# A change to a kernel

A Trainium2 kernel in Tile. Each change is traced through the code before it is run; then its result is given, and at the end why.

## The inputs

From the reference program:

~~~python
D_MODEL = 1024
BATCH = 1
SEQ = 1024
DEPTH = 2
GRID_W = 64
CTX_LEN = 256
EPS = 1e-6
POOL_WINDOWS = (2, 4, 8, 16)
POOL_GROUPS = len(POOL_WINDOWS)
POOL_GROUP_DIM = D_MODEL // 8
POOL_WIDTH = POOL_GROUPS * POOL_GROUP_DIM
SGU_HEADS = 4
SGU_HEAD_DIM = D_MODEL // 8
SGU_WIDTH = SGU_HEADS * SGU_HEAD_DIM
CHUNK = 128
AB_IN = 2 * POOL_WIDTH + 3 * SGU_WIDTH
AB_MIX = POOL_WIDTH + SGU_WIDTH
FNET_HEADS = 4
FNET_HEAD_DIM = D_MODEL // 8
FNET_WIDTH = FNET_HEADS * FNET_HEAD_DIM
MLA_HEADS = 8
QK_NOPE = 64
QK_ROPE = 32
V_DIM = 64
Q_LORA = D_MODEL // 4
KV_LORA = D_MODEL // 8
MLA_WIDTH = MLA_HEADS * V_DIM
CD_IN = 2 * FNET_WIDTH + Q_LORA + KV_LORA + QK_ROPE + MLA_WIDTH
CD_MIX = FNET_WIDTH + MLA_WIDTH
ROPE_AXIS = QK_ROPE // 2
ROPE_BASE = 10000.0
Q_BLOCK = 128
ALPHA = (2 * DEPTH) ** 0.25
BETA = (8 * DEPTH) ** -0.25
N_EVEN = (DEPTH + 1) // 2
N_ODD = DEPTH // 2
kernel_name = "hybrid_pool_sgu_fnet_mla_diffusion_block"
~~~

The reference program's inputs, by name, type and shape:

~~~text
x: float32 [1, 1024, 1024]
c: float32 [1, 1024]
ctx: float32 [1, 256, 1024]
c_ctx: float32 [1024]
ab_w_mod: float32 [1, 1024, 3072]
ab_b_mod: float32 [1, 3072]
ab_w_in: float32 [1, 1024, 2560]
ab_pool_w: float32 [1, 4, 128, 128]
ab_pool_scale: float32 [1, 512]
ab_sgu_w: float32 [1, 4, 128, 128]
ab_sgu_b: float32 [1, 4, 128]
ab_w_out: float32 [1, 1024, 1024]
ab_ln_g: float32 [1, 1024]
ab_ln_b: float32 [1, 1024]
cd_w_mod: float32 [1, 1024, 3072]
cd_b_mod: float32 [1, 3072]
cd_w_in: float32 [1, 1024, 1952]
cd_fnet_w: float32 [1, 512, 512]
cd_q_norm: float32 [1, 256]
cd_kv_norm: float32 [1, 128]
cd_w_q_up: float32 [1, 256, 768]
cd_w_kv_up: float32 [1, 128, 1024]
cd_w_out: float32 [1, 1024, 1024]
cd_ln_g: float32 [1, 1024]
cd_ln_b: float32 [1, 1024]
~~~

## The kernel

This version passes the check below. Parts that the changes do not touch are left out, as marked.

~~~python
import math
from contextlib import ExitStack
import numpy as np
import concourse.bass as bass
import concourse.tile as tile
from concourse import mybir
from concourse.masks import make_identity
F32 = mybir.dt.float32
F32R = mybir.dt.float32r
AF = mybir.ActivationFunctionType
ALU = mybir.AluOpType
AX = mybir.AxisListType
PSUM = bass.MemoryType.PSUM
DRAM = bass.MemoryType.DRAM
P = 128
D = 1024
S = 1024
C = 256
T = S + C
NT = T // P
NL = S // P
KT = D // P
# ... lines 23 to 25 left out
HEADS = 8
ROPE = 32
NOPE = 64
VD = 64
DK = NOPE + ROPE
SCALE = DK ** -0.5
GRID_W = 64
R_C, R_PS, R_G0, R_B0, R_BM0, R_BM1, R_QN, R_KN, R_ALL = 0, 16, 20, 28, 36, 60, 84, 86, 87
def _f(ap):
    return ap.bitcast(F32)
# ... lines 36 to 40 left out
def _body(nc, tc, A, ctx):
    def pool(name, bufs=1, side=None, space=None, stack=ctx):
        kw = {}
        if side:
            kw["side"] = side
        if space is not None:
            kw["space"] = space
        return stack.enter_context(tc.tile_pool(name=name, bufs=bufs, reuse_waits="tile", **kw))
    psums, st_ps = [], [ExitStack()]
    psums.append(pool("psum", space=PSUM, stack=st_ps[0]))
    def next_psum(name):
        st_ps[0].close()
# ... lines 53 to 67 stand in the diff
        return psums[-1].tile(list(shape), F32, tag="tr", name=name, bufs=TR[len(psums)])
    wp = pool("wp", bufs=2)
    keep = pool("keep")
    dram = pool("dram", space=DRAM)
    xn_d = dram.tile([S, D], F32, name="xn_d")
    ident = con.tile([P, P], F32, name="ident")
    make_identity(nc, ident)
# ... lines 75 to 78 left out
    def pin(ins):
        return tc.keep_in_program_order(ins)
    def split(dH, dL, src, h="v", l="p", ordered=False):
        keep = pin if ordered else (lambda ins: ins)
        keep(nc.vector.tensor_copy(dH, src) if h == "v" else nc.scalar.copy(dH, src))
        keep((nc.gpsimd if l == "p" else nc.vector).tensor_sub(dL, src, _f(dH)))
    class Weights:
        def __init__(self):
            self.order, self.state = [], {}
        def add(self, name, src, nk, n, dst=None, eng=None):
            self.order.append(name)
            self.state[name] = dict(src=src, nk=nk, n=n, dst=dst, eng=eng, todo=None)
        def fetch(self, name, lag=0.0, step=3.0, dst=None, ahead=2):
            w = self.state[name]
            if w["todo"] is not None:
                return
            nk, n = w["nk"], w["n"]
            if dst is None:
                h = wp.tile([P, 2048], F32R, tag="wH", name="wH_" + name)
                l = wp.tile([P, 2048], F32R, tag="wL", name="wL_" + name)
# ... lines 99 to 102 left out
            w["hl"], w["todo"] = (h, l), []
            per = max(1, min(nk, 1024 // n))
            eng = w["eng"] or ("v", "p")
            for i, k0 in enumerate(range(0, nk, per)):
                kk = min(per, nk - k0)
                def step_fn(i=i, k0=k0, kk=kk):
                    split(h[:, k0:k0 + kk, :], l[:, k0:k0 + kk, :], w["raw"][i], eng[0], eng[1], name in ("fi1", "wk", "ga1"))
                def dma_fn(i=i, k0=k0, kk=kk):
                    raw = wp.tile([P, 1024], F32, tag="raw", name=f"raw_{name}_{k0}", bufs=3)
                    rv = raw[:, :kk * n].rearrange("p (k n) -> p k n", k=kk)
                    nc.sync.dma_start(out=rv, in_=w["src"][:, k0:k0 + kk, :])
                    w.setdefault("raw", {})[i] = rv
                w["todo"].append([dma_fn, step_fn, 0])
            for i, it in enumerate(w["todo"]):
                if i < ahead:
                    self._go(it, 1)
                defer(lag + i * step, lambda it=it, i=i: (self._go(it, 2), i + 2 < len(w["todo"]) and
                                                         self._go(w["todo"][i + 2], 1)))
        @staticmethod
        def _go(it, upto):
            while it[2] < upto:
                it[it[2]]()
                it[2] += 1
        def step(self, name, i):
            self._go(self.state[name]["todo"][i], 2)
# ... lines 128 to 135 left out
    W = Weights()
    def w_cols(w, c0, n):
        return w[:, c0:c0 + n].rearrange("(k p) n -> p k n", p=P)
    clock = [0.0]
# ... lines 140 to 143 left out
        queue.sort(key=lambda q: q[0])
    def tick(upto=None):
        if busy[0]:
            return
        busy[0] = True
        while queue and queue[0][0] <= (clock[0] if upto is None else upto):
            queue.pop(0)[1]()
        busy[0] = False
    def flush():
        tick(1e18)
    def spread(fns, dt, lag=0.0):
# ... lines 155 to 169 left out
    def rsqrt(sp, v, n, name, bias=EPS, keep=lambda ins: ins):
# ... lines 171 to 174 left out
        keep(nc.vector.tensor_scalar(e, v, 1.0, bias, op0=ALU.mult, op1=ALU.add))
# ... lines 176 to 203 left out
    def ps_0(name, shape=(P, 512), tag="md"):
        return psums[-1].tile(list(shape), F32, tag=tag, name=name, bufs=1)
# ... lines 206 to 213 left out
        for _ in range(n):
# ... lines 215 to 218 left out
    SEG = ((0, 512), (512, 512), (1024, 256))
    PASS = tuple((k, k + 1) for k in range(KT))
# ... lines 221 to 235 left out
    at = ((0, 0), (0, 1), (0, 2), (1, 0), (1, 1), (2, 0), (2, 1), (1, 2))
    xT = [S567[i][:, j * T:(j + 1) * T] for i, j in at]
    def fill(p, sg):
        cnd = 0 if sg < 2 else 1
        a0, n = SEG[sg]
        x = xT[p][:, a0:a0 + n]
        hi = tok(h0, K0, 0, p, a0, n)
        bias, scale = mod0[:, p, cnd:cnd + 1], mod0[:, 8 + p, cnd:cnd + 1]
        pin(nc.scalar.activation(hi, x, AF.Identity, bias=bias, scale=scale))
        pin(nc.gpsimd.tensor_scalar(x, x, scale, bias, op0=ALU.mult, op1=ALU.add))
    def low(p, sg):
        a0, n = SEG[sg]
        hi, lo = (tok(h0, K0, a, p, a0, n) for a in (0, 1))
        pin(nc.vector.tensor_sub(lo, xT[p][:, a0:a0 + n], _f(hi)))
# ... lines 250 to 260 left out
        for a0, n in ((0, 512), (512, 768)):
# ... lines 262 to 273 left out
    def mods_turn(p):
        pj = ps_0(f"pj{p}", (P, 4, 4, 32))
        k0, k1 = PASS[p]
# ... lines 277 to 279 left out
        pin(nc.vector.tensor_reduce(out=msum[:, :n], in_=pj[:, :n, :, 0:2].rearrange("p j g c -> p j c g"), axis=AX.X, op=ALU.add))
# ... lines 281 to 285 left out
    def products(p, u):
        sg, j_ = UNITS[u]
        a0, nt = SEG[sg]
# ... lines 289 to 337 left out
    def build_block(xs, sc_of, sh_of, b, name):
        def step(kp):
            pt = ps_tr(f"pt{name}_{kp}", (P, 2, 256))
# ... lines 341 to 358 left out
    def t_group(wh, wl, hs, at_, evac, segs=(0, 1, 2)):
        for sg in segs:
            a0, n = SEG[sg]
# ... lines 362 to 369 left out
    def half_mm(ps, lhsT, w, hf):
        for k in range(4):
            kk = 4 * hf + k
# ... lines 373 to 399 left out
        W.add(nm, w_cols(w0, c0, 256), KT, 256, eng=("s", "v"))
# ... lines 401 to 407 left out
    def weighted(w, c0, cnds, acc, name, done):
        def step(k):
            raw = wp.tile([P, 1024], F32, tag="raw", name=f"rawm{name}{k}", bufs=3)
            nc.sync.dma_start(out=raw, in_=w[k * P:(k + 1) * P, c0:c0 + 1024])
            def add():
                for i, cn in enumerate(cnds):
                    s = scv[:, cn, k:k + 1]
                    for q in range(2):
                        c = slice(q * 512, (q + 1) * 512)
                        o = acc(i, c)
                        if k == 0:
                            pin(nc.vector.tensor_scalar(o, raw[:, c], s, None, op0=ALU.mult))
                        elif i == 0 or k % 2 == 0:
                            pin(nc.vector.scalar_tensor_tensor(o, raw[:, c], s, o, op0=ALU.mult, op1=ALU.add))
                        else:
                            tmp = hp.tile([P, 512], F32, tag="h32", name="tmp", bufs=2)
                            nc.scalar.activation(tmp, raw[:, c], AF.Copy, scale=s)
                            nc.gpsimd.tensor_add(o, o, tmp)
                if k == KT - 1:
                    defer(8.0, lambda: done(acc))
# ... lines 428 to 456 left out
            def turn():
                pt = ps_tr("ps_t2", (P, 4, 4, 32))
                for j in range(4):
                    nc.tensor.transpose(pt[:, j].rearrange("p g c -> p (g c)"), row[:, j * P:(j + 1) * P], ident)
                clock[0] += 0.44
                defer(1.0, lambda: mod_add(q, pt))
# ... lines 463 to 485 left out
    PADW = 8 + S + 8 + C + 8
# ... lines 487 to 491 left out
            nx = pp.tile([P, PADW], F32, tag="S", name=f"S{g}{lv}", bufs=2)
# ... lines 493 to 498 left out
        for q, e0 in enumerate((8, S, 8 + S + 8, 8 + S + C)):
# ... lines 500 to 512 left out
        ps = ps_tr("ps_p")
        mm3(ps[:, :n], [(pwH[:, g * P:(g + 1) * P], pwL[:, g * P:(g + 1) * P], dH[:, :n], dL[:, :n])])
        y, pv, sc = y_of(sg, g), ps[:, :n].rearrange("p (t c) -> p t c", c=P), cols[:, R_PS + g:R_PS + g + 1]
# ... lines 516 to 523 left out
    for ch in (1, 0):
# ... lines 525 to 531 left out
        def ev_a(sg, j, ps, pads=pads):
# ... lines 533 to 544 left out
        def ev_ga(sg, j, ps, ch=ch):
            g = 2 * ch + j
            y, pv, n = y_of(sg, g), ps.rearrange("p (t c) -> p t c", c=P), SEG[sg][1]
# ... lines 548 to 605 left out
        def ev_u(sg, j, ps, ch=ch):
# ... lines 607 to 617 left out
    for ch in range(2):
        wh, wl = W.use(f"gb{ch}")
        def ev_g(sg, j, ps, ch=ch):
# ... lines 621 to 624 left out
        if ch == 1:
            wo = [None]
            for n in (1, 2):
                hl = slot(keep, n - 1, [P, 2, 2048], F32R, f"wo{n}")
# ... lines 629 to 650 left out
    def y_mm(ps, yhl, n, c=slice(0, 512)):
# ... lines 652 to 667 left out
        nc.scalar.activation(r, r, AF.Identity, bias=nb, scale=rs)
# ... lines 669 to 681 left out
    ps_of = {}
# ... lines 683 to 718 left out
    st_k = ExitStack()
    cH = slot(keep, 0, [P, 4096], F32R, "cH")
    keep2 = pool("keep2", stack=st_k)
    cL = keep2.tile([P, 2 * S + T], F32R, name="cL")
# ... lines 723 to 733 left out
    def c_turn(t, z):
        lat = t < NL
        js = range(0 if lat else 2, 3)
        pt = ps_tr("pt_c", (P, 3, P))
# ... lines 738 to 752 left out
        ps = ps_mm("ps_c")
# ... lines 754 to 778 left out
    X = slot(var, 7, [P, NL, 512], F32, "X")
# ... lines 780 to 787 left out
    dg = slot(keep, 1, [P, 4, S], F32, "dg")
# ... lines 789 to 799 left out
    for hd in range(4):
        defer(8.0 + 6.0 * hd, lambda hd=hd: fold_x(hd))
    for hd in range(2):
# ... lines 803 to 812 left out
    for hd in (2, 3):
# ... lines 814 to 818 left out
    def stage1_odd(hd):
        xh = xh_of[hd]
        po = ps_mm("po")
        mm3(po, [(xh[:, 0, 4 + i], xh[:, 1, 4 + i], k1H[:, i, :], k1L[:, i, :]) for i in range(4)])
        po3 = po.rearrange("p (v n) -> p v n", v=2)
        odd = [d[:, :, 0:256] for d in uv_of(hd)]
        nc.scalar.copy(odd[0], po3)
        nc.vector.tensor_sub(odd[1], po3, _f(odd[0]))
    def stage1_even(hd):
        xh = xh_of[hd]
        pe = ps_mm("pe")
# ... lines 830 to 833 left out
        even = [d[:, :, 256:512].rearrange("p v (a n) -> p v a n", a=2) for d in uv_of(hd)]
# ... lines 835 to 837 left out
        nc.scalar.copy(even[0], pe4)
        for v in range(2):
            nc.vector.tensor_sub(even[1][:, v], pe4[:, v], _f(even[0][:, v]))
        for i in range(2):
            pin(nc.gpsimd.tensor_scalar(uv[hd // 2][:, hd % 2, i, 768:769], u5[:, 0:1], 0.0, 0.0, op0=ALU.mult, op1=ALU.mult))
# ... lines 843 to 845 left out
    def stage2(hd, u5r):
        uvh = uv[hd // 2][:, hd % 2]
        cs = lambda hl, v: (k2H, k2L)[hl][:, 4, v * P:(v + 1) * P]
        pP = ps_tr("pP")
        pQ = ps_tr("pQ")
        p5 = ps_tr("p5", (P, 2))
# ... lines 852 to 854 left out
        qs = fp.tile([P, 512], F32, tag=("xpp", "qs")[hd % 2], name="qs")
        nc.scalar.copy(qs, pQ)
        def rows():
            yt = YT[hd // 2][:, hd % 2]
            y = yb[:, hd % 2, 0]
            nc.vector.tensor_sub(y[:, 1:512:2], pP[:, 0:256], qs[:, 0:256])
            nc.vector.tensor_sub(y[:, 0:512:4], pP[:, 256:384], qs[:, 256:384])
            nc.vector.tensor_sub(y[:, 2:512:4], pP[:, 384:512], qs[:, 384:512])
# ... lines 863 to 865 left out
            nc.vector.tensor_add(y[:, 511:0:-2], pP[:, 0:256], qs[:, 0:256])
            nc.vector.tensor_add(y[:, 508:0:-4], pP[:, 257:384], qs[:, 257:384])
            nc.vector.tensor_add(y[:, 510:0:-4], pP[:, 384:512], qs[:, 384:512])
            split(yt[:, 0, 512:S], yt[:, 1, 512:S], y, "s", "v")
        return rows
    for hd in range(4):
# ... lines 872 to 874 left out
    tick()
    mid, rows, yb = {}, {}, None
    for step in ("E0", "E1", "S0", "E2", "Y0", "S1", "E3", "Y1", "S2", "Y2", "S3", "Y3"):
        hd = int(step[1])
        if step[0] == "E":
            mid[hd] = stage1_even(hd)
            yb = yb or fp.tile([P, 2, 2, 512], F32, tag="xh0", name="yb")
        elif step[0] == "S":
            rows[hd] = stage2(hd, mid[hd])
# ... lines 884 to 889 stand in the diff
    def stage3(ps, ot, q, ii):
        s = slice(q * 512, (q + 1) * 512)
        for i in ii:
            yt = YT[i // 2][:, i % 2, :, s]
            for n, (a, b) in enumerate(((fwH, 0), (fwH, 1), (fwL, 0))):
                mm = nc.tensor.matmul(ps, lhsT=a[:, i, ot * P:(ot + 1) * P], rhs=yt[:, b], start=(i == 0 and n == 0),
                                      stop=(i == 3 and n == 2))
                if (ot, q) == units[-1]:
                    pin(mm)
            clock[0] += 0.64
            tick()
    def stage3_gate(ps, ot, q):
        s = slice(q * 512, (q + 1) * 512)
        mul = nc.vector.tensor_mul(fg[:, ot, s], ps, fg[:, ot, s])
        if (ot, q) == units[-1]:
            pin(mul)
    krp = wp.tile([P, 1024], F32, tag="raw", name="krp", bufs=3)[:, :NT * DK].rearrange("p (t d) -> p t d", d=DK)
    pin(nc.gpsimd.memset(krp[:, :, 0:NOPE], 0.0))
    pin(nc.gpsimd.tensor_copy(krp[:, :, NOPE:DK], krn))
# ... lines 909 to 987 stand in the diff
    st3.close()
    st_var.close()
    st5 = ExitStack()
    st_f = ExitStack()
    qp = pool("qp", side="right", stack=st_f)
    ap_ = pool("ap", side="right", stack=st5)
    tab = pool("keep3", stack=st_k).tile([P, S], F32, name="tab")
    nc.sync.dma_start(out=tab[NOPE:DK], in_=A["ropeT"][:, 0, :])
    nc.sync.dma_start(out=tab[DK:P], in_=A["ropeT"][:, 1, :])
    kT = []
    for i in range(2):
        kt = ap_.tile([DK, 2, T], F32R, name=f"kT{i}")
        kT.append([kt[:, :, a0:a0 + n] for a0, n in SEG])
    kT.append([wp.tile([P, 2, n], F32R, tag="raw", name=f"kT2_{a0}", bufs=3)[:DK] for a0, n in SEG])
    ckH = cH[:, 2 * S:2 * S + T]
    ckL = cL[:, 2 * S:2 * S + T]
    kr32 = ap_.tile([P, T], F32, tag="p32", name="kr32", bufs=5)
    for b_, (a0, n) in enumerate(SEG):
        for kt in kT[:2]:
            nc.scalar.copy(kt[b_][NOPE:DK, 0], pt_k[b_][NOPE:DK, :n])
        nc.scalar.copy(kr32[NOPE:DK, a0:a0 + n], pt_k[b_][NOPE:DK, :n])
        for kt in kT[:2]:
# ... lines 1010 to 1029 stand in the diff
        if pr != 2:
# ... lines 1031 to 1128 stand in the diff
        for i, src in enumerate((fg, dg)):
            k = slice(4 * i, 4 * i + 4)
# ... lines 1131 to 1161 stand in the diff
            hl = slot(keep, 0, [P, 2, 2048], F32R, "wz2")
            z2.extend((hl[:, 0], hl[:, 1]))
        W.fetch(f"z{n}", 1e9, dst=z2)
    def z_step(i):
        w = W.state[f"z{i // 4}"]
        if i == 12:
            w["hl"] = [qp.tile([P, 2048], F32R, tag="qT", name=f"wz3{c_}", bufs=2).rearrange("p (k n) -> p k n", k=4)
                       for c_ in "HL"]
        r, k = i % 4 // 2, i % 4
        split(w["hl"][0][:, k:k + 1], w["hl"][1][:, k:k + 1], w["raw"][r][:, k - 2 * r:k - 2 * r + 1], "s", "p", True)
        if k % 2:
            w["todo"][r][2] = 2
# ... lines 1174 to 1217 stand in the diff
    fin = pool("fin", stack=st_f)
    gate1 = fin.tile([P, D], F32, name="gate1")
    nc.sync.dma_start(out=gate1, in_=gate1_d.partition_broadcast(P))
    vec = {}
    for nm in ("ab_ln_g", "ab_ln_b", "cd_ln_g", "cd_ln_b"):
        vec[nm] = fin.tile([P, D], F32, name="v_" + nm)
        nc.sync.dma_start(out=vec[nm], in_=A[nm].partition_broadcast(P))
    def z_row(t):
        xt = fin.tile([P, D], F32, tag="xt", name=f"xf{t}", bufs=2)
        nc.sync.dma_start(out=xt, in_=xn_d[t * P:(t + 1) * P, :])
        nc.gpsimd.tensor_mul(xt, xt, vec["ab_ln_g"])
        nc.gpsimd.tensor_add(xt, xt, vec["ab_ln_b"])
        return xt
# ... lines 1231 to 1236 stand in the diff
        nc.vector.bn_stats(bs[:, i, :], ps)
    for t in range(NL):
        last = t == NL - 1
        parts = 4 if last else 2
        wd = D // parts
        r = fin.tile([P, D], F32, tag="r", name=f"rz{t}", bufs=2)
        bs = fin.tile([P, 4, 6], F32, tag="bs", name=f"bz{t}", bufs=2)
        pss = []
# ... lines 1245 to 1251 stand in the diff
            z_residual(bs, pss[q], slice(q * wd, (q + 1) * wd), xr[t], q)
        if t + 2 < NL:
            yz[t + 2] = z_split(t + 2, fin)
            xr[t + 2] = z_row(t + 2)
        mv = fin.tile([P, 2], F32, tag="mvz", name="mvz", bufs=2)
        nc.vector.bn_aggr(mv, bs[:, :parts].rearrange("p a b -> p (a b)"))
        if last:
            nm = fin.tile([P, 1], F32, name="nm")
            nc.vector.tensor_scalar(nm, mv[:, 0:1], -1.0, None, op0=ALU.mult)
        rs = rsqrt(fin, mv[:, 1:2], 1, f"z{t}")
        rows = []
        for q, ps in enumerate(pss):
            c = slice(q * wd, (q + 1) * wd)
            if last and q > 1:
                nc.scalar.activation(r[:, c], ps, AF.Identity, bias=nm, scale=1.0)
                nc.gpsimd.tensor_mul(r[:, c], r[:, c], vec["cd_ln_g"][:, c])
                rows.append(r[:, c])
            else:
                nc.vector.scalar_tensor_tensor(ps, ps, mv[:, 0:1], vec["cd_ln_g"][:, c], op0=ALU.subtract, op1=ALU.mult)
                rows.append(ps)
        for q, row in enumerate(rows):
            c = slice(q * wd, (q + 1) * wd)
            nc.vector.scalar_tensor_tensor(r[:, c], row, rs, vec["cd_ln_b"][:, c], op0=ALU.mult, op1=ALU.add)
            if parts == 2 or q % 2:
                c = slice(q * 512 // (parts // 2) - (256 if parts == 4 else 0), (q + 1) * wd)
                (nc.scalar if c.stop == D else nc.sync).dma_start(out=A["out"][t * P:(t + 1) * P, c], in_=r[:, c])
    st_f.close()
    st_ps[0].close()
def _tables():
    edge = np.ones((4, 32), np.float32)
    for g, w in enumerate(WINDOWS):
        for si, L in enumerate((S, C)):
# ... lines 1284 to 1294 left out
    a0 = 2 * np.pi * ((n * 4 * m) % 1024) / 1024
    s0 = np.sin(a0)
# ... lines 1297 to 1301 left out
    dft2 = np.concatenate([
        np.concatenate([np.cos(a0), s0], 1),
        np.concatenate([np.cos(a2), np.sin(a2)], 1),
        np.concatenate([np.cos(ac) * nrm, np.sin(ac) * nrm], 1)], 0)
    rowp = (np.arange(S) // GRID_W).astype(np.float32)
    colp = (np.arange(S) % GRID_W).astype(np.float32)
    inv = (np.float32(10000.0) ** (-np.arange(0, 16, 2, dtype=np.float32) / np.float32(16))).astype(np.float32)
    cos = np.zeros((S, ROPE), np.float32)
    sin = np.zeros((S, ROPE), np.float32)
# ... lines 1311 to 1348 left out
    A = {k: nc.dram_tensor(f"in_{k}", v.shape, F32, kind="ExternalInput").ap() for k, v in arrays.items()}
# ... lines 1350 to 1354 left out
~~~

## The check

Each version is built for the chip and then run in the instruction-level simulator with its race detector on. The run must end, and the outputs must be finite and agree with the reference within bounds. A version can fail by a data race, a semaphore race, a deadlock, NaN or inf, wrong values, a read of memory that it has not written, or a refusal by the build. The simulator fills memory that was never written with NaN and refuses most reads of bytes that still belong to an earlier tile. Tile gives a tile its slot at its first write; tiles of one tag take their slots in the order in which the code first writes them, while other ready work may be reordered; a deadlock over slots is found when the kernel is built.

## Change 1, to the kernel above

~~~diff
--- before.py
+++ after.py
@@ -53,15 +53,8 @@
         st_ps[0] = ctx.enter_context(ExitStack())
         psums.append(pool(name, space=PSUM, stack=st_ps[0]))
     con = pool("con")
-    MM = (0, 0, 4, 4, 3)
-    TR = (0, 2, 4, 3, 5)
-    PRELUDE = "yxyzNkNkRkuxyxyxrSxyqyzSSMrxMNRESxNExNNvEMzqNEESryzMxSvENMMxNEMyEEMSyMySSvR"
-    PATTERN = (
-        "HzAAxMMxLSHHArXNRLyLMEESrSXyExMSMNTEAREyzSMSrMEHRXMrXATxoSTLNdHLTAMEHLESMHASTEAXLTSAMNHyxERHELyESAMT"
-        "rLSToMXzRdHSMHNEALLxTyESHTzMAErSMLMXHRXNSxrxELXAxEAyXAoyMSySTMETMxHzyNEHSzLRdrEXMTSHALMxSLTETyASHMTH"
-        "ANLEESRMrLMzHLAXSEMxTAyNHRSoLdTMTrEHSLMEASEXTAzMSNHAxLEHEXyLESzAXMxSxyRMMyXrRxyNTHArSTLoEdTMHLHLSMEE"
-        "ATARHLTSXMSANHMTxAELSXHEryxXxLEMyRASMoyXxTyHNEdrLSXTxMAXyHLSMXxXyExEATRxySTHTAHMNLLSEAyAHEzTSorLHXMT"
-        "dLExSATRrMSMTHNHLEyAEAHLMSLTSEHXRLMTzMxAAyHoNLTESEETSSTdM")
+    MM = (0, 0, 4)
+    TR = (0, 2, 4, 2)
     def ps_mm(name, shape=(P, 512)):
         return psums[-1].tile(list(shape), F32, tag="mm", name=name, bufs=MM[len(psums)])
     def ps_tr(name, shape=(P, 512)):
@@ -884,6 +877,10 @@
         else:
             rows[hd]()
     next_psum("psum_a")
+    odd = psums[-1].tile([P, 1536], F32, name="odd")
+    even = psums[-1].tile([P, 1536], F32, name="even")
+    bank = [x[:, i * 512:(i + 1) * 512] for x in (odd, even) for i in range(3)]
+    sums, small = odd[:, 1280:1536], even[:, 0:256]
     fwH, fwL = W.use("fw", ahead=False)
     W.fetch("wq", 0.0, 0.0)
     tick()
@@ -909,79 +906,122 @@
     pt_k = []
     def turn_k(t):
         if t % 4 == 0:
-            pt_k.append(ps_tr("pt_k"))
+            pt_k.append(ps_tr("pt_k") if t < 8 else bank[3][:, 256:512])
         nc.tensor.transpose(pt_k[t // 4][:DK, (t % 4) * P:(t % 4 + 1) * P], krp[:, t, :], ident)
     spread([lambda t=t: turn_k(t) for t in range(NT)], 0.5, 6.0)
     warm = fp.tile([P, 2], F32, tag="u5", name="warm", bufs=2)
     nc.vector.memset(warm, 0.0)
     nc.scalar.activation(warm, warm, AF.Exp)
     qT_of, V_of, P_of, mx_of, pT_of = {}, {}, {}, {}, {}
-    todo = {c: [] for c in "uqkvXSMNERrTHLAodxyz"}
-    def put(c, *fns):
-        todo[c[0]].append((c, fns))
-    def run(letters):
-        for t in letters:
-            n = 0
-            if t == "X":
-                n = next((i for i, x in enumerate(todo[t]) if x[1][1]()), len(todo[t]))
-            if n < len(todo[t]):
-                c, fns = todo[t].pop(n)
-                fns[0]()
-                if len(c) > 1:
-                    put(c[1:], *fns[1:])
+    engine = dict.fromkeys(("PE", "DVE", "ACT", "POOL"), 0.0)
+    LAG = {"PE": 0.25, "DVE": 0.12, "ACT": 0.12, "POOL": 0.2}
+    when, chains, rows_done = {}, [], [0]
+    def chain(kind, key, *steps):
+        chains.append(dict(kind=kind, key=key, steps=list(steps), at=0, ready=0.0))
+    def advance():
+        best, seen = None, set()
+        for c in chains:
+            work, issue, needs, gives = c["steps"][0]
+            kind = c["kind"]
+            if kind in "ST":
+                if (kind, c["at"]) in seen:
+                    continue
+                seen.add((kind, c["at"]))
+            elif kind == "X" and not c["at"] and 2 * c["key"] > rows_done[0] + 6:
+                continue
+            at = [n() if callable(n) else when.get(n) for n in needs]
+            if None in at:
+                continue
+            ready = max([c["ready"]] + at)
+            start = max([ready] + [engine[e] for e, _ in work])
+            on_pe = bool(work) and work[0][0] == "PE"
+            rank = "TASXZ".index(kind if len(work) != 1 or work[0][1] != A_TIME else "A") if on_pe else ready
+            if on_pe and kind == "X" and 2 * c["key"] <= rows_done[0] + 2:
+                rank = -1
+            k = (round(start, 3), rank, c["key"])
+            if best is None or k < best[0]:
+                best = (k, c, start)
+        if best is None:
+            for c in [c for c in chains if c["kind"] != "X"][4:40]:
+                print("STUCK", c["kind"], c["key"], len(c["steps"]), [n for n in c["steps"][0][2] if (n() is None if callable(n) else n not in when)])
+        _, c, start = best
+        work, issue, needs, gives = c["steps"].pop(0)
+        c["at"] += 1
+        c["ready"] = start
+        for e, t in work:
+            engine[e] = max(engine[e], start) + t
+            c["ready"] = max(c["ready"], engine[e] + LAG[e])
+        if gives is not None:
+            when[gives] = c["ready"]
+        if not c["steps"]:
+            chains.remove(c)
+        issue()
+    A_TIME = 0.48
     def mm3p(out, aH, aL, bH, bL):
         for i, (a, b) in enumerate(((aH, bH), (aH, bL), (aL, bH))):
             pin(nc.tensor.matmul(out, lhsT=a, rhs=b, start=(i == 0), stop=(i == 2)))
-    def q_piece(hd, qq):
+    def q_piece(hd, qq, now=None):
         s = slice(qq * 256, (qq + 1) * 256)
-        pq = (ps_mm if (hd, qq) < (0, 2) else ps_tr)("pq")[:, 0:256]
+        pq = small if now is None else now
         cw = slice(hd * P, (hd + 1) * P)
-        n = 0
-        for k in range(2):
-            x = slice(k * S + qq * 256, k * S + qq * 256 + 256)
-            for a, b in ((wqH, cH), (wqH, cL), (wqL, cH)):
-                pin(nc.tensor.matmul(pq, lhsT=a[:, k, cw], rhs=b[:, x], start=(n == 0), stop=(n == 5)))
-                n += 1
+        n = 4 * hd + qq
+        def product():
+            i = 0
+            for k in range(2):
+                x = slice(k * S + qq * 256, k * S + qq * 256 + 256)
+                for a, b in ((wqH, cH), (wqH, cL), (wqL, cH)):
+                    pin(nc.tensor.matmul(pq, lhsT=a[:, k, cw], rhs=b[:, x], start=(i == 0), stop=(i == 5)))
+                    i += 1
         t32 = []
         def take():
             t32.append(ap_.tile([P, 256], F32, tag="q32", name="q32", bufs=1))
-            pin(nc.scalar.activation(t32[0], pq, AF.Copy, scale=SCALE))
+            t32.append(ap_.tile([P, 256], F32, tag="qsw", name="qsw", bufs=1))
+            q32, qs = t32
+            pin(nc.scalar.activation(q32[0:DK], pq[0:DK], AF.Copy, scale=SCALE))
+            pin(nc.vector.scalar_tensor_tensor(qs[NOPE:DK], pq[DK:P], SCALE, tab[DK:P, s], op0=ALU.mult, op1=ALU.mult))
         def turn():
-            q32 = t32[0]
-            qs = ap_.tile([P, 256], F32, tag="qsw", name="qsw", bufs=1)
-            pin(nc.vector.tensor_mul(qs[NOPE:DK], q32[DK:P], tab[DK:P, s]))
+            q32, qs = t32
             pin(nc.gpsimd.tensor_mul(q32[NOPE:DK], q32[NOPE:DK], tab[NOPE:DK, s]))
             pin(nc.gpsimd.tensor_add(q32[NOPE:DK], q32[NOPE:DK], qs[NOPE:DK]))
-        def parts():
-            q32 = t32[0]
+        def high():
             if hd not in qT_of:
                 qT_of[hd] = qp.tile([DK, 2, S], F32R, tag="qT", name=f"qT{hd}", bufs=2)
+            pin(nc.scalar.copy(qT_of[hd][:, 0, s], t32[0][0:DK]))
+        def low():
             qT = qT_of[hd]
-            pin(nc.scalar.copy(qT[:, 0, s], q32[0:DK]))
-            pin(nc.gpsimd.tensor_sub(qT[:, 1, s], q32[0:DK], _f(qT[:, 0, s])))
-        put("xyz", take, turn, parts)
+            pin(nc.gpsimd.tensor_sub(qT[:, 1, s], t32[0][0:DK], _f(qT[:, 0, s])))
+        rest = [([("ACT", 0.36), ("DVE", 0.36)], take, [("q", n - 1)] if n else [], ("out", "q", n)),
+                ([("POOL", 1.45)], turn, [], None),
+                ([("ACT", 0.38)], high, [("s", hd * NL - 1 - NL)] if hd > 1 else [], None),
+                ([("POOL", 0.73)], low, [], ("q", n))]
+        if now is not None:
+            product()
+            chain("X", -9, *rest)
+            return
+        side_piece(max(4 * hd - 2 + qq, -9 if hd == 0 else 0), [("PE", 0.72)], product, rest, ("out", "q", n), [])
     wkH, wkL = (w[:, :, 0:256] for w in (fwH, fwL))
     def wk(c0, n):
         return [w[:, c0 // 256, c0 % 256:c0 % 256 + n] for w in (wkH, wkL)]
     units = [(ot, q) for ot in range(4) for q in range(2)]
-    first = [(ps_mm("ps_y"), ot, q) for ot, q in units[:3]]
+    ps_u = [bank[i] for i in (0, 1, 2, 4, 0, 1, 2, 0)]
+    first = [(ps_u[i], ot, q) for i, (ot, q) in enumerate(units[:3])]
     for u in first:
         stage3(*u, (0, 1, 2))
     for u in first:
         stage3(*u, (3,))
         stage3_gate(*u)
     for ot, q in units[3:]:
-        ps = ps_mm("ps_y")
+        ps = ps_u[units.index((ot, q))]
         if (ot, q) == units[5]:
             W.fetch("wk", 1e9, dst=(wkH, wkL))
         if (ot, q) == units[-1]:
             wqH, wqL = W.use("wq", ahead=False)
             W.use("wk", ahead=False)
-            q_piece(0, 0)
-            q_piece(0, 1)
+            q_piece(0, 0, small)
+            q_piece(0, 1, bank[5][:, 0:256])
         stage3(ps, ot, q, range(4))
         if (ot, q) == units[-1]:
-            put("u", lambda ps=ps, ot=ot, q=q: stage3_gate(ps, ot, q))
+            chain("X", -8, ([("DVE", 0.61)], lambda ps=ps, ot=ot, q=q: stage3_gate(ps, ot, q), [], ("u",)))
         else:
             stage3_gate(ps, ot, q)
     st4.close()
@@ -1010,20 +1050,28 @@
             nc.gpsimd.tensor_sub(kt[b_][NOPE:DK, 1], kr32[NOPE:DK, a0:a0 + n], _f(kt[b_][NOPE:DK, 0]))
     def k_shared(b_):
         pin(nc.gpsimd.tensor_scalar(kT[2][b_][NOPE:DK], _f(kT[0][b_][NOPE:DK]), 1.0, 1.0, op0=ALU.mult, op1=ALU.mult))
-    def k_piece(hd, b_):
-        a0, n = SEG[b_]
-        pk = ps_tr("pk")
+    def k_piece(hd, a0, n):
+        pk = []
         wH, wL = wk(hd * NOPE, 2 * NOPE)
         s = slice(a0, a0 + n)
-        mm3p(pk[:, :n], wH, wL, ckH[:, s], ckL[:, s])
-        parts = [(pk[i * NOPE:(i + 1) * NOPE, :n], kT[(hd + i) % 3][b_]) for i in range(2)]
+        b_ = a0 // 512
+        def product():
+            pk.append(small if hd else ps_tr("pk"))
+            mm3p(pk[0][:, :n], wH, wL, ckH[:, s], ckL[:, s])
+        def part(i):
+            c = slice(a0 - b_ * 512, a0 - b_ * 512 + n)
+            return pk[0][i * NOPE:(i + 1) * NOPE, :n], kT[(hd + i) % 3][b_][:, :, c]
         def high():
-            for po, kt in parts:
+            for po, kt in map(part, range(2)):
                 pin(nc.scalar.copy(kt[0:NOPE, 0], po))
         def low():
-            for po, kt in parts:
+            for po, kt in map(part, range(2)):
                 pin(nc.vector.tensor_sub(kt[0:NOPE, 1], po, _f(kt[0:NOPE, 0])))
-        put("xy", high, low)
+        t = n / 256
+        rest = [([("ACT", 0.14 + 0.44 * t)], high, [], None),
+                ([("DVE", 0.14 + 0.54 * t)], low, [], ("k", hd // 2, a0 // 256))]
+        (side_piece if hd else turn_piece)(4 * hd - 2, [("PE", 0.36 * t)], product, rest, ("k", hd // 2, a0 // 256),
+                                           [("s", hd * NL - 1 - NL)] if hd else [])
     def values(t, pr):
         if pr not in V_of and pr != 2:
             V_of[pr] = ap_.tile([P, NT, 2, 2, VD], F32R, tag="V", name=f"V{pr}", bufs=2)
@@ -1031,98 +1079,148 @@
             return V_of[pr][:, t]
         v = (fwH, fwL)[t // 4][:, t % 4, 256:512] if t < 8 else cH[:, 3584 - 256 * (t - 8):3840 - 256 * (t - 8)]
         return v.rearrange("p (h a d) -> p h a d", h=2, a=2)
-    def v_piece(prs, ts):
+    def v_piece(prs, ts, key, needs=()):
         n = len(prs) * P
-        pv = ps_tr("pv")
         wH, wL = wk(512 + prs[0] * P, n)
-        for i, t in enumerate(ts):
-            x = slice(t * P, (t + 1) * P)
-            mm3p(pv[:, i * n:(i + 1) * n], ckH[:, x], ckL[:, x], wH, wL)
-        if len(ts) > 1:
-            values(ts[0], prs[0])
-            parts = [(pv[:, :len(ts) * P].rearrange("p (t h d) -> p t h d", h=2, d=VD), V_of[prs[0]][:, ts[0]:ts[-1] + 1])]
-        else:
-            parts = [(pv[:, i * P:(i + 1) * P].rearrange("p (h d) -> p h d", d=VD), values(ts[0], pr))
-                     for i, pr in enumerate(prs)]
+        pv, parts = [], []
+        def product():
+            pv.append(ps_tr("pv") if len(ts) > 1 else small)
+            for i, t in enumerate(ts):
+                x = slice(t * P, (t + 1) * P)
+                mm3p(pv[0][:, i * n:(i + 1) * n], ckH[:, x], ckL[:, x], wH, wL)
         def high():
+            p_ = pv[0]
+            if len(ts) > 1:
+                values(ts[0], prs[0])
+                parts.append((p_[:, :len(ts) * P].rearrange("p (t h d) -> p t h d", h=2, d=VD),
+                              V_of[prs[0]][:, ts[0]:ts[-1] + 1]))
+            else:
+                parts.extend((p_[:, i * P:(i + 1) * P].rearrange("p (h d) -> p h d", d=VD), values(ts[0], pr))
+                             for i, pr in enumerate(prs))
             for po, v in parts:
                 pin(nc.scalar.copy(v[..., 0, :], po))
         def low():
             for po, v in parts:
                 pin(nc.vector.tensor_sub(v[..., 1, :], po, _f(v[..., 0, :])))
-        put("xy", high, low)
-    def s_piece(i, j):
+        w = len(prs) * len(ts)
+        ev = ("v", prs[0], ts[-1])
+        rest = [([("ACT", 0.12 * len(prs) + 0.12 * w)], high, [], None), ([("DVE", 0.08 * len(prs) + 0.13 * w)], low, [], ev)]
+        (turn_piece if len(ts) > 1 else side_piece)(key, [("PE", 0.33 * len(ts) + (0.03 if len(prs) > 1 else 0.0))], product, rest, ev, list(needs))
+    small_out, turn_out, small_todo = [], [], [0]
+    def side_piece(key, work, product, rest, out, needs):
+        def go():
+            small_out.append(out)
+            small_todo[0] -= 1
+            product()
+        small_todo[0] += 1
+        chain("X", key, (work, go, needs + [lambda: when.get(small_out[-1]) if small_out else 0.0], None), *rest)
+    def turn_ready():
+        return when.get(turn_out[-2]) if len(turn_out) > 1 else 0.0
+    def turn_piece(key, work, product, rest, out, needs):
+        def go():
+            turn_out.append(out)
+            product()
+        chain("X", key, (work, go, needs + [turn_ready], None), *rest)
+    def row_tile(i):
         hd, qt = i // NL, i % NL
-        qT, kt = qT_of[hd], kT[hd % 3][j]
-        k0, n = SEG[j]
         qs_ = slice(qt * P, (qt + 1) * P)
-        if j == 0:
-            mx_of[i] = ap_.tile([P, 10], F32, tag="mx", name="mx", bufs=4), []
-        mx, sc = mx_of[i]
-        ps = psums[-1].tile([P, n], F32, tag="mm", name=f"s{j}", bufs=MM[3])
-        sc.append(ps)
-        mm3p(ps, qT[:, 0, qs_], qT[:, 1, qs_], kt[:, 0], kt[:, 1])
+        sc = (even, odd)[i % 2]
+        cols_ = ((512, 1024, 256), (0, 512, 1024))[i % 2]
+        rows = (even[:, 256:1536], odd[:, 0:1280])[i % 2]
+        mine = []
+        def scores(j):
+            k0, n = SEG[j]
+            kt, qT = kT[hd % 3][j], qT_of[hd]
+            mm3p(sc[:, cols_[j]:cols_[j] + n], qT[:, 0, qs_], qT[:, 1, qs_], kt[:, 0], kt[:, 1])
         def top():
-            pin(nc.vector.tensor_reduce(out=mx[:, j:j + 1], in_=ps, axis=AX.X, op=ALU.max))
-        count["S"] += 1
-        if j < 2:
-            put("M", top)
-            return
-        p32 = ap_.tile([P, T], F32, tag="p32", name=f"p32_{i}", bufs=5)
-        P_of[i] = p32
-        def raise_(e):
-            e0, en = SEG[e]
-            pin(nc.scalar.activation(p32[:, e0:e0 + en], sc[e], AF.Exp, bias=mx[:, 3:4], scale=1.0,
-                                     accum_out=mx[:, 4 + e:5 + e]))
-        def total():
-            pin(nc.vector.tensor_reduce(out=mx[:, 7:8], in_=mx[:, 4:7], axis=AX.X, op=ALU.add))
+            mine.append(ap_.tile([P, 4], F32, tag="mx", name="mx", bufs=4))
+            pin(nc.vector.tensor_reduce(out=mine[0][:, 0:1], in_=rows, axis=AX.X, op=ALU.max, negate=True))
+        def raise_():
+            P_of[i] = ap_.tile([P, T], F32, tag="p32", name=f"p32_{i}", bufs=5)
+            mx = mine[0]
+            pin(nc.scalar.activation(P_of[i], rows, AF.Exp, bias=mx[:, 0:1], scale=1.0, accum_out=mx[:, 1:2]))
+        def invert():
+            pin(nc.vector.reciprocal(mine[0][:, 2:3], mine[0][:, 1:2]))
         def divide():
-            pin(nc.vector.reciprocal(mx[:, 8:9], mx[:, 7:8]))
-            pin(nc.gpsimd.tensor_scalar(p32, p32, mx[:, 8:9], 1.0, op0=ALU.mult, op1=ALU.mult))
-            count["r"] += 1
-        def bias():
-            pin(nc.vector.tensor_reduce(out=mx[:, 3:4], in_=mx[:, 0:3], axis=AX.X, op=ALU.max, negate=True))
-            for e in range(3):
-                put("E" if e < 2 else "ERr", lambda e=e: raise_(e), *((total, divide) if e == 2 else ()))
-        put("MN", top, bias)
+            pin(nc.gpsimd.tensor_scalar(P_of[i], P_of[i], mine[0][:, 2:3], 1.0, op0=ALU.mult, op1=ALU.mult))
+        def count_row():
+            scores(2)
+            rows_done[0] += 1
+        need = [("q", 4 * hd + qt // 2)] + [("k", hd // 2, g) for g in ((0, 1, 2, 3, 4) if hd > 1 else (0, 2, 4))]
+        if i < 2:
+            need += [("u",), ("out", "q", 1)]
+        apart = [("a", (i - 1) // 2 - LEAD - 1)] if i % 2 and (i - 1) // 2 - LEAD > 0 else []
+        if hd % 3 == 2:
+            need += [("ks", g) for g in range(3)]
+        chain("S", i, ([("PE", 0.68)], lambda: scores(0), need + ([("e", i - 2)] if i > 1 else []), None),
+              ([("PE", 0.68)], lambda: scores(1), [], None),
+              ([("PE", 0.36)], count_row, apart, ("s", i)),
+              ([("DVE", 1.42)], top, [("r", i - 4)] if i > 3 else [], None),
+              ([("ACT", 1.25)], raise_, [("t", (i - 5) // 2, 4)] if i > 4 else [], ("e", i)),
+              ([("DVE", 0.17)], invert, [], ("r", i)),
+              ([("POOL", 1.34)], divide, [], ("p", i)))
+    def place(i, k):
+        k = k if i % 2 else (k + 2) % NT
+        return slice(k * P, (k + 1) * P)
     def t_piece(B, kp):
-        pt = ps_tr("pt_p")
-        for kk in range(2):
-            for i in range(2):
+        hd, qb = B // 4, B % 4
+        lo, hi = (slice(0, 64), slice(64, 128)) if hd % 2 == 0 else (slice(64, 128), slice(0, 64))
+        here = {}
+        def turn():
+            turn_out.append(("l", B, kp))
+            pt = here["pt"] = ps_tr("pt_p")
+            for kk in range(2):
+                for i in range(2):
+                    pin(nc.tensor.transpose(pt[:, kk * 256 + i * P:kk * 256 + (i + 1) * P],
+                                            P_of[2 * B + i][:, place(2 * B + i, 2 * kp + kk)], ident))
+        def high():
+            here["pT"] = ap_.tile([P, 2, 512], F32R, tag="pT", name="pT", bufs=3)
+            pin(nc.scalar.copy(here["pT"][:, 0, :], here["pt"]))
+        def low():
+            pT = here["pT"]
+            pin(nc.vector.tensor_sub(pT[:, 1, :], here["pt"], _f(pT[:, 0, :])))
+        def add():
+            pT = here["pT"]
+            for kk in range(2):
                 k = 2 * kp + kk
-                pin(nc.tensor.transpose(pt[:, kk * 256 + i * P:kk * 256 + (i + 1) * P],
-                                        P_of[2 * B + i][:, k * P:(k + 1) * P], ident))
-        def high():
-            pT_of[B, kp] = ap_.tile([P, 2, 512], F32R, tag="pT", name="pT", bufs=3)
-            pin(nc.scalar.copy(pT_of[B, kp][:, 0, :], pt))
-        def low():
-            pT = pT_of[B, kp]
-            pin(nc.vector.tensor_sub(pT[:, 1, :], pt, _f(pT[:, 0, :])))
-        put("HLA", high, low, lambda: a_piece(B, kp))
-    av_of = {}
-    def a_piece(B, kp):
-        hd, qb = B // 4, B % 4
-        if kp == 0:
-            av_of[B] = psums[-1].tile([P, 256], F32, tag="av", name="av", bufs=1)
-        av = av_of[B]
-        pT = pT_of.pop((B, kp))
-        for kk in range(2):
-            k = 2 * kp + kk
-            vv = values(k, hd // 2)[:, hd % 2].rearrange("p a d -> p (a d)")
-            for hl in (0, 1):
-                pin(nc.tensor.matmul(av, lhsT=vv, rhs=pT[:, hl, kk * 256:(kk + 1) * 256],
-                                     start=(k == 0 and hl == 0), stop=(k == NT - 1 and hl == 1)))
-        count["A"] += 1
-        if kp < NT // 2 - 1:
-            return
-        block_end(B)
-        o = ap_.tile([P, 256], F32, tag="o", name="o", bufs=1)
-        lo, hi = (slice(0, 64), slice(64, 128)) if hd % 2 == 0 else (slice(64, 128), slice(0, 64))
-        dv = dg[lo, hd // 2, qb * 256:(qb + 1) * 256]
+                vv = values(k, hd // 2)[:, hd % 2].rearrange("p a d -> p (a d)")
+                for hl in (0, 1):
+                    pin(nc.tensor.matmul(sums, lhsT=vv, rhs=pT[:, hl, kk * 256:(kk + 1) * 256],
+                                         start=(k == 0 and hl == 0), stop=(k == NT - 1 and hl == 1)))
+        def take():
+            here["o"] = ap_.tile([P, 256], F32, tag="o", name="o", bufs=1)
+            pin(nc.scalar.copy(here["o"][lo], sums[hi]))
         def join():
-            pin(nc.vector.tensor_add(o[lo], av[lo], o[lo]))
+            pin(nc.vector.tensor_add(here["o"][lo], sums[lo], here["o"][lo]))
+        def gate():
+            o, dv = here["o"], dg[lo, hd // 2, qb * 256:(qb + 1) * 256]
             pin(nc.gpsimd.tensor_mul(dv, dv, o[lo]))
-        put("od", lambda: pin(nc.scalar.copy(o[lo], av[hi])), join)
+        n = B * 5 + kp
+        pr = hd // 2
+        if kp:
+            before = [("a_", n - 1)]
+        else:
+            before = [("d", B - 1)] if B else []
+            if 2 * (B + LEAD) + 1 < HEADS * NL:
+                before += [("s", 2 * (B + LEAD) + 1)]
+        if pr == 0:
+            vs = [("v", 0, min(4 * (kp // 2) + 3, NT - 1))]
+        else:
+            vs = [("v", min(pr, 2), 2 * kp), ("v", min(pr, 2), 2 * kp + 1)]
+        steps = [([("PE", 0.44)], turn, [("p", 2 * B), ("p", 2 * B + 1), turn_ready], ("t", B, kp)),
+                 ([("ACT", 0.50)], high, [("a_", n - 3)] if n > 2 else [], None),
+                 ([("DVE", 0.61)], low, [], ("l", B, kp)),
+                 ([("PE", A_TIME)], add, before + vs, ("a_", n))]
+        if kp == NT // 2 - 1:
+            work, issue, needs, gives = steps.pop()
+            def add_last():
+                issue()
+                when["a", B] = 0.0
+            steps += [(work, add_last, needs, gives),
+                      ([("ACT", 0.36)], take, [("g", B - 1)] if B else [], None),
+                      ([("DVE", 0.34)], join, [], ("d", B)),
+                      ([("POOL", 0.73)], gate, [], ("g", B))]
+        chain("T", n, *steps)
     def z_split(t, sp):
         s = slice(t * P, (t + 1) * P)
         yhl = sp.tile([P, 2, KT, P], F32R, tag="yhl", name=f"yz{t}", bufs=2)
@@ -1131,31 +1229,28 @@
             split(yhl[:, 0, k], yhl[:, 1, k], src[:, :, s], "s", "p")
         return yhl
     NB = HEADS * 4
-    LEAD = 3
-    count = {"S": 0, "A": 0, "r": 0}
+    LEAD = 2
     tail = {}
-    def block_end(B):
-        if B == NB - 3:
-            st_k.close()
-            fin0 = pool("fin0", stack=st_f)
-            tail["y"] = [z_split(t, fin0) for t in range(2)]
-        clock[0] += 8.0
-        tick()
-    side = []
+    for g in range(2):
+        q_piece(0, 2 + g)
+    for a0, n in SEG:
+        k_piece(0, a0, n)
+    for t in range(0, NT, 4):
+        v_piece((0,), range(t, min(t + 4, NT)), -7 + t)
+    for g in range(3):
+        chain("X", 2, ([("POOL", (1.25, 1.25, 0.65)[g])], lambda g=g: k_shared(g), [("s", 0)], ("ks", g)))
     for n in range(1, HEADS):
-        free = lambda n=n: count["S"] >= (n - 1) * NL * 3
         if n % 2 == 0:
-            side += [(4 * n - 2, lambda n=n, g=g: k_piece(n, g), free) for g in range(3)]
-        side += [(4 * n - 2 + g, lambda n=n, g=g: q_piece(n, g), free) for g in range(4)]
-    side += [(3, lambda g=g: k_shared(g), lambda: count["S"] > 0) for g in range(3)]
-    side += [(8, lambda t=t: v_piece((1,), (t,)), lambda: True) for t in range(NT)]
-    side += [(16, lambda t=t: v_piece((2, 3), (t,)), lambda: count["A"] >= 4 * NT) for t in range(NT)]
-    for x in sorted(side, key=lambda x: x[0]):
-        put("X", *x[1:])
+            for a0 in range(0, T, 256):
+                k_piece(n, a0, 256)
+        for g in range(4):
+            q_piece(n, g)
+    for t in range(NT):
+        v_piece((1,), (t,), 5)
+        v_piece((2, 3), (t,), 13, [("a_", 39)])
     def z_load():
         W.fetch("z0", 1e9)
         W.fetch("z1", 1e9, ahead=1)
-        count["z"] = count["A"] + 3
     z2 = []
     def z_room(n):
         if n == 2:
@@ -1174,44 +1269,45 @@
         if i == 1:
             W._go(W.state["z1"]["todo"][1], 1)
     wo, ps_of = [], {}
+    def z_rows(t):
+        if t == 0:
+            st_k.close()
+            tail["in"] = pool("fin0", stack=st_f)
+            tail["y"] = []
+        tail["y"].append(z_split(t, tail["in"]))
     def z_piece(t, kk):
         if kk == 0:
-            ps_of[t, 0] = ps_mm("ps_z")
+            ps_of[t, 0] = bank[4 + t]
         if not wo:
             wo.extend(W.use(f"z{i}", ahead=False) for i in range(2))
         y = tail["y"][t]
         for i, (a, b) in enumerate(((0, 0), (0, 1), (1, 0))):
             pin(nc.tensor.matmul(ps_of[t, 0], lhsT=y[:, a, kk], rhs=wo[kk // 4][b][:, kk % 4],
                                  start=(kk + i == 0), stop=(kk == KT - 1 and i == 2)))
-    put("X", z_load, lambda: len(todo["X"]) == 35 and count["A"] >= (NB - 8) * NT // 2)
-    for i in range(8):
-        put("X", lambda i=i: z_step(i), lambda: count["A"] >= count.get("z", 1e9))
-    put("X", lambda: z_room(2), lambda: count["A"] >= (NB - 6) * NT // 2)
-    for i in range(8, 12):
-        put("X", lambda i=i: z_step(i), lambda: count["A"] >= (NB - 5) * NT // 2)
-    put("X", lambda: z_room(3), lambda: W.state["z2"]["todo"] is not None and W.state["z2"]["todo"][1][2] == 2)
-    for i in range(12, 16):
-        put("X", lambda i=i: z_step(i), lambda: count["r"] == HEADS * NL)
+    def side_done():
+        return None if small_todo[0] else 0.0
+    def later(key, dt):
+        return lambda: when[key] + dt if key in when else None
+    quarter = [("ACT", 0.58), ("POOL", 1.3)]
+    steps = [([], z_load, [("a_", 5 * (NB - 8) - 1), side_done], ("z", 0))]
+    steps += [(quarter, lambda i=i: z_step(i), [later(("z", 0), 12.0)], ("zs", i)) for i in range(8)]
+    steps += [([], lambda: z_room(2), [("a_", 5 * (NB - 6) - 1)], ("z", 2))]
+    steps += [(quarter, lambda i=i: z_step(i), [later(("z", 2), 8.0)], ("zs", i)) for i in range(8, 12)]
+    steps += [([], lambda: z_room(3), [], ("z", 3))]
+    steps += [(quarter, lambda i=i: z_step(i), [("r", HEADS * NL - 1), later(("z", 3), 8.0)], ("zs", i)) for i in range(12, 16)]
+    chain("Z", 0, *steps)
+    chain("Z", 1, *[([("ACT", 1.0), ("POOL", 2.6)], lambda t=t: z_rows(t), [("g", NB - 4), side_done], ("zy", t)) for t in range(2)])
     for t in range(2):
-        for k in range(KT):
-            put("X", lambda t=t, k=k: z_piece(t, k), lambda: not todo["S"] and "y" in tail)
-    for g in range(2):
-        put("q", lambda g=g: q_piece(0, 2 + g))
-    for g in range(3):
-        put("k", lambda g=g: k_piece(0, g))
-    for t in range(0, NT, 4):
-        put("v", lambda t=t: v_piece((0,), range(t, min(t + 4, NT))))
+        chain("Z", 2 + t, *[([("PE", 0.68)], lambda t=t, k=k: z_piece(t, k), [("zy", t), ("e", HEADS * NL - 2), ("zs", 7)], ("zp", t, k))
+                            for k in range(KT)])
     for i in range(HEADS * NL):
-        for j in range(3):
-            put("S", lambda i=i, j=j: s_piece(i, j))
+        row_tile(i)
     for B in range(NB):
         for kp in range(NT // 2):
-            put("T", lambda B=B, kp=kp: t_piece(B, kp))
-    run(PRELUDE)
-    for _ in range(NB // 8):
-        run(PATTERN)
-    while any(todo.values()):
-        run("EMNRrTHLAodXxyz")
+            t_piece(B, kp)
+    while chains:
+        advance()
+    print("SCHED", engine, max(when["s", 63], 0), when["a_", 159])
     yz = dict(enumerate(tail["y"]))
     flush()
     st5.close()
@@ -1231,6 +1327,8 @@
     for n in (2, 3):
         wo.append(W.use(f"z{n}", ahead=False))
     xr = {0: z_row(0), 1: z_row(1)}
+    ring = bank[0:2] + [ps_tr(f"ps_z{i}") for i in range(2)] + bank[2:6]
+    next_bank = [0]
     def z_residual(bs, ps, c, xt, i):
         nc.vector.tensor_mul(ps, ps, gate1[:, c])
         nc.vector.scalar_tensor_tensor(ps, xt[:, c], ALPHA, ps, op0=ALU.mult, op1=ALU.add)
@@ -1245,7 +1343,8 @@
         for q in range(parts):
             ps = ps_of.get((t, q))
             if ps is None:
-                ps = (ps_tr if q % 2 else ps_mm)("ps_z")
+                ps = ring[next_bank[0] % 8]
+                next_bank[0] += 1
                 for n in range(2):
                     y_mm(ps[:, :wd], yz[t], 2 * (q * wd // 512) + n, slice(q * wd % 512, q * wd % 512 + wd))
             pss.append(ps[:, :wd])
~~~

### Trace

1. Hunks in order.
   - `MM`/`TR` shrink to `(0, 0, 4)` and `(0, 2, 4, 2)`, and `PRELUDE`/`PATTERN` go.
   - After `psum_a`: PSUM tiles `odd` and `even` ([P,1536]), `bank` (6 slices), `sums = odd[:,1280:1536]`, `small = even[:,0:256]`.
   - Attention hunk: `turn_k`'s third tile moves to `bank[3][:,256:512]`. Letter queues become `chain`/`advance` with a time model. `q_piece` evacuates from PSUM on ACT and DVE. `stage3` takes fixed banks.
   - `k_piece`, `v_piece`, `row_tile`, `t_piece` are rewritten, and `mx` is [P,4].
   - LEAD is 2, the z work becomes Z chains, and the output stage uses `ring`.

2. PSUM space. 1536 fp32 is 6144 B, three banks of 2 KiB. Two tiles take 6 and `tr` takes TR[3]=2, so 8 of 8. A `ps_mm` call in the third pool would index past `MM`; the printed calls after `next_psum("psum_a")` are all replaced (`ps_u`, `small`, `bank[5][:, 0:256]`, `bank[4 + t]`, `ring`). That fits exactly.

3. Shared banks and the written bits. `sums` shares odd's third bank with an odd row's third segment (columns 1024:1280). The Trainium skill's PSUM page says a starting matmul clears the bits of the whole bank in its quadrants, so a score group inside an open `sums` group would turn an add into an overwrite.
   - Block B's first add has `before += [("s", 2 * (B + LEAD) + 1)]`: B=0 waits for row 5, B=29 for row 63, and 30 and 31 have no later row.
   - An odd row's segment 2 carries `apart`, B index `(i-1)//2 - 3`: row 5 none, row 7 waits for ("a",0), row 63 for ("a",28).
   - So row 7's group is issued after block 0's last add and before block 1's first. All are pinned on PE, and the groups never interleave.

4. `small` shares even's first bank with an even row's segment 2 (256:512). `mm3p` and `product()` each issue a whole group in one call, all pinned. The third `pt_k` also lies there and its transposes are not pinned. They come from `spread` at lag 6.0 to 10.5, while `stage3` advances the clock 32 × 0.64 = 20.5, so they are traced before `q_piece(0, 0, small)`, called at the last unit. Accesses of one bank within one tensor are kept in queue order by Tile, so no transpose falls inside the group.

5. Does a second `small` product overwrite q(0,0) before it is taken? `small_out` is empty after `q_piece(0,0,small)`, so `when.get(...) if small_out else 0.0` lets q(0,2) go at time 0. Its key is 0, so its rank is -1, ahead of the take's rank 0.0. Run by hand: on the first `advance`, PE candidates with start 0.0 and rank -1 have keys -7, -3, 1 (v), -2 (k), 0 and 1 (q). Key -7 wins and adds 0.33·4 = 1.32 to PE. On the second, every PE candidate starts at 1.32 while q(0,0)'s take starts at 0.0 with key -9, ahead of `u` at -8. The take is traced before q(0,2). The margin is the time model rather than a need, but the model is deterministic.

6. Later users of `small`: each waits for `small_out[-1]`. A q piece gives ("out","q",n) at its take, k and v pieces give it at `low`, so both PSUM reads are traced first. Take n waits for ("q",n-1); keys rise with n, so q(n+1) does not get `small` ahead of q(n).

7. `tr` slots: `turn_ready` asks for the last but one release, which matches two buffers. The first two `pt_k` tiles fill both, but their copies are traced before `k_piece(0)` runs, so those slots release.

8. Score layout. An even row puts segments 0, 1, 2 at 512, 1024, 256 and reads 256:1536, so tokens 1024.. come first. `place` gives `(k + 2) % NT`: k=0 → block 2, k=7 → 9, k=8 → 0. Odd rows are straight. All 1280 columns are written before `top`. One reduce and one Exp span three banks, which the skill's advanced page allows. Tile serializes the accesses to a shared bank between engines, so no collision.

9. Operands of the new evacuation: `scalar_tensor_tensor(qs[NOPE:DK], pq[DK:P], SCALE, tab[DK:P, s])` has one PSUM input, both inputs start at partition 96, and the immediate is fp32. `tab` is defined and its loads traced before any chain step runs. Legal.

10. Tile reuse.
    - p32: 5 buffers, `kr32` first, so P_of[5] takes P_of[0]'s slot after ("t",0,4).
    - pT: 3 buffers, `high` waits for ("a_",n-3).
    - mx: top(i) waits for ("r",i-4), though the slot is freed by divide(i-4). Could POOL hold that divide behind work needing DVE after top(i)? The divide is ready 0.12 after the reciprocal, while four rows of PE work take about 16 units and POOL carries under its share; it is traced well before.
    - kT: k_piece(2) waits for s7, (4) for s23, (6) for s39, the last readers of the overwritten heads.
    - V3 replaces V0 after a_39, the end of head 1.

11. Does the ordering cycle? Block 0's adds need s5, which needs e3, and e3 needs no transpose. Then e5 needs t(0,4), which needs a_0 and a_1 through pT, available after s5. In general s(2B+5) needs e(2B+3), needing t(B-1,4), and ("a",B-1). Everything points backward.

12. Tail. z_load waits for a_119, the end of head 5, and `side_done`; fwH's V and the kT[2] raw slots are then free. Three raw DMAs start, and the fourth comes at i==1, after raw 0's second quarter. `z_rows` waits for ("g",28), head 7's first query block, which holds tokens 0..255 = t 0 and 1. It closes `st_k`; is q31 still reading `tab`? g28 implies s61, and q31 (key 29) was eligible at 52 rows, so it is long traced. z_piece writes bank 4 and 5 after e62.

13. Output ring: t=0 takes bank4 and ring[0], t=1 bank5 and ring[1], t=2 the tr pair, t=3 banks 2 and 3, t=4 banks 4 and 5, t=7 four slots ring[4..7]. Each slice is within one bank, and reuse follows tracked reads.

14. Weighing: no certain fault appeared. The soft spots are orders guarded by modelled time (steps 5, 10 and 12); a slip would give wrong values or a slot deadlock. The riskiest new access is the `sums` group in the odd scores' bank, closed by `apart` together with `before += [("s", 2 * (B + LEAD) + 1)]`. Forecast: it passes. The `print` lines do not alter the instructions.

Verdict before the run: it passes the check (chance of passing: 79 in 100).

### Result

The version passed the check.

## Why change 1 passed

A near version was refused by the build:

~~~text
ValueError: Not enough space for pool "psum_a" with 18 kb per partition, max_allocated=0 in MemoryType.PSUM. There was 8 banks left
  Pool allocated at kernel.py:48
  line 1450, in kernel: hybrid_block(tc, A)
  line 39, in hybrid_block: with ctx:
~~~

From that version to this one:

~~~diff
--- before.py
+++ after.py
@@ -54,6 +54,6 @@
         psums.append(pool(name, space=PSUM, stack=st_ps[0]))
     con = pool("con")
-    MM = (0, 0, 4, 4, 3)
-    TR = (0, 2, 4, 3, 5)
+    MM = (0, 0, 4)
+    TR = (0, 2, 4, 2)
     def ps_mm(name, shape=(P, 512)):
         return psums[-1].tile(list(shape), F32, tag="mm", name=name, bufs=MM[len(psums)])
@@ -1308,4 +1308,5 @@
     while chains:
         advance()
+    print("SCHED", engine, max(when["s", 63], 0), when["a_", 159])
     yz = dict(enumerate(tail["y"]))
     flush()
~~~

The tightest place is the third PSUM pool. `odd` and `even` are [P, 1536] fp32 tiles: 1536 × 4 = 6144 B, three 2 KiB banks each, six together. The tag `tr` takes `TR[len(psums)]` buffers of one bank. The new `TR = (0, 2, 4, 2)` gives 2, so 6 + 2 = 8 banks, all that the PSUM page of the Trainium skill gives a partition.

The near version kept `TR = (0, 2, 4, 3, 5)`. Index 3 gives 3, so 6 + 3 = 9 banks, 18 KiB. That is the message: `Not enough space for pool "psum_a" with 18 kb per partition`, with `8 banks left`. `MM` adds nothing, since no printed call after `next_psum("psum_a")` uses `ps_mm`; the added `print` creates no instruction. The limit therefore comes from the message and the skill page, the count from the code.

With six banks for scores and two for `tr`, `sums` has no bank of its own and lies in the third bank of odd rows. By the skill's rule a starting matmul clears the bits of the whole bank in its quadrants. `apart` and `before += [("s", 2 * (B + LEAD) + 1)]` keep the two groups from interleaving. What happens without those two lines was not run.

On a chip. No chip run of this version is shown, and a pass in the simulator leaves that open.

The trace in hindsight. Step 2 decided the space question, with 6 + 2 = 8 banks, which the near version's 9 confirms; step 3 closed the bit hazard correctly: rows 5 and 63 for blocks 0 and 29, ("a",0) for row 7 and ("a",28) for row 63.

False in step 11: t(0,4) "needs a_0 and a_1 through pT". Its turn waits for `turn_ready`, then ("l",0,2); the third `high` has no add in its needs, because of `if n > 2`, and `pT` has three buffers. So t(0,4) needs no add. The absence of a cycle stands.

Step 10's divide margin was estimated from modelled times, and step 4 relied on `spread`, whose body is left out. Step 4's 20.5 also counts the last unit, whose `stage3` follows `q_piece(0, 0, small)`; at that call 28 × 0.64 = 17.9 had passed, which is still more than 10.5. The pass settles the time-order doubts of steps 5, 10 and 12 for the checker only.

To carry over. When a change adds multi-bank PSUM tiles to a pool, add their banks to the buffers that the per-pool table gives the other tags at that pool's index, against 8 banks. Where an accumulator then shares a bank with other matmul groups, check for waits in both directions between them.
